# A change to a kernel

A Trainium2 kernel in Tile. Each change is traced through the code before it is run; then its result is given, and at the end why.

## The inputs

From the reference program:

~~~python
D_MODEL = 1024
BATCH = 1
SEQ = 1024
DEPTH = 1
DEC_BATCH = 8
DEC_SEQ = 4
PAST_LEN = 8192
PAGE_SIZE = 128
M_HEADS = 4
M_DK = D_MODEL // 8
M_DV = D_MODEL // 8
M_WIDTH = M_HEADS * M_DV
M_CHUNK = 128
A_HEADS = 8
A_KV_HEADS = 2
A_GROUP = A_HEADS // A_KV_HEADS
A_HEAD_DIM = 64
A_WIDTH = A_HEADS * A_HEAD_DIM
A_KV_WIDTH = A_KV_HEADS * A_HEAD_DIM
WINDOW = 128
ROT_DIM = A_HEAD_DIM // 4
ROPE_THETA = 500000.0
NORM_EPS = 1e-6
IN_SIZES = (M_HEADS * M_DK, M_HEADS * M_DK, M_WIDTH, M_HEADS, M_HEADS, M_WIDTH, M_WIDTH,
            A_WIDTH, A_KV_WIDTH, A_KV_WIDTH, A_WIDTH, D_MODEL, D_MODEL)
IN_COLS = sum(IN_SIZES)
kernel_name = 'hybrid_mlstm_swa_sink_step'
_drawn_inputs = setup_inputs
def setup_inputs(seed: int = 0) -> dict:
    key = jax.random.key(seed)
    ks = jax.random.split(key, 24)
    f32 = jnp.float32
    cw = min(WINDOW, PAST_LEN)
    nrm = lambda k, shape, s: jax.random.normal(k, shape, f32) * s
    b_f = jnp.linspace(3.0, 6.0, M_HEADS, dtype=f32)[None, :] + nrm(ks[17], (DEPTH, M_HEADS), 0.1)
    return {
        'x_prompt': nrm(ks[0], (BATCH, SEQ, D_MODEL), 1.0),
        'x_sample': nrm(ks[1], (DEC_BATCH, DEC_SEQ, D_MODEL), 1.0),
        'state_C': nrm(ks[2], (DEPTH, DEC_BATCH, M_HEADS, M_DK, M_DV), 1.0),
        'state_n': nrm(ks[3], (DEPTH, DEC_BATCH, M_HEADS, M_DK), 1.0),
        'state_m': jax.random.uniform(ks[4], (DEPTH, DEC_BATCH, M_HEADS), f32, 0.0, 2.0),
        'cache_k': nrm(ks[5], (DEPTH, DEC_BATCH, cw, A_KV_HEADS, A_HEAD_DIM), 1.0),
        'cache_v': nrm(ks[6], (DEPTH, DEC_BATCH, cw, A_KV_HEADS, A_HEAD_DIM), 1.0),
        'c_prompt': nrm(ks[7], (BATCH, D_MODEL), 1.0),
        'c_sample': nrm(ks[8], (DEC_BATCH, D_MODEL), 1.0),
        'w_ada': nrm(ks[9], (DEPTH, D_MODEL, 3 * D_MODEL), 0.5 * D_MODEL ** -0.5),
        'b_ada': nrm(ks[10], (DEPTH, 3 * D_MODEL), 0.02),
        'g_norm': 1.0 + nrm(ks[11], (DEPTH, D_MODEL), 0.02),
        'w_in': nrm(ks[12], (DEPTH, D_MODEL, IN_COLS), D_MODEL ** -0.5),
        'b_igate': nrm(ks[13], (DEPTH, M_HEADS), 0.1) - 1.0,
        'b_fgate': b_f,
        'g_mnorm': 1.0 + nrm(ks[14], (DEPTH, M_WIDTH), 0.02),
        'sinks': nrm(ks[15], (DEPTH, A_HEADS), 1.0),
        'w_m_out': nrm(ks[16], (DEPTH, M_WIDTH, D_MODEL), M_WIDTH ** -0.5),
        'w_a_out': nrm(ks[18], (DEPTH, A_WIDTH, D_MODEL), A_WIDTH ** -0.5),
        'w_out': nrm(ks[19], (DEPTH, D_MODEL, D_MODEL), D_MODEL ** -0.5),
        'g_final': 1.0 + nrm(ks[20], (D_MODEL,), 0.02),
    }
def setup_inputs(seed=0):
    import zlib
    import numpy as np
    out = dict(_drawn_inputs(seed))
    spreads = {}
    factors = {}
    for name, (base, spread) in spreads.items():
        noise = np.random.default_rng([zlib.crc32(name.encode()), seed]).standard_normal(out[name].shape)
        drawn = base * np.exp(spread * noise) if base else spread * noise
        out[name] = __import__('jax').numpy.asarray(drawn.astype(out[name].dtype))
    for name, factor in factors.items():
        out[name] = (out[name] * factor).astype(out[name].dtype)
    return out
~~~

## The kernel

This version passes the check below. Parts that the changes do not touch are left out, as marked.

~~~python
from contextlib import ExitStack, contextmanager
import numpy as np
import concourse.bacc as bacc
import concourse.bass as bass
import concourse.tile as tile
from concourse import mybir
from concourse.bass_utils import run_bass_kernel_spmd
F32 = mybir.dt.float32
F32R = mybir.dt.float32r
I32 = mybir.dt.int32
BF16 = mybir.dt.bfloat16
AF = mybir.ActivationFunctionType
# ... lines 13 to 17 left out
SEQ = 1024
NB = 8
# ... lines 20 to 23 left out
NH = 4
# ... lines 25 to 94 left out
class Side:
    def __init__(self, each, limits, quiet):
        self.each, self.free = each, {}
        self.now, self.last, self.quiet, self.products = 0.0, 0.0, quiet, 0
        self.streams = {n: {"max": m, "gap": g, "wait": [], "live": [], "next": 0.0} for n, (m, g) in limits.items()}
    def add(self, stream, gen, banks=""):
        self.streams[stream]["wait"].append((gen, banks))
    def begin(self, st):
        gen, banks = st["wait"].pop(0)
        st["live"].append([gen, self.now, banks, 0])
        st["next"] = self.now + st["gap"]
    def step(self, item):
        try:
            lag, banks, *turns = next(item[0])
            item[1:] = self.now + lag, banks, sum(turns)
# ... lines 110 to 113 left out
    def tick(self, visit=False):
        self.each()
        for st in self.streams.values():
            if st["wait"] and len(st["live"]) < st["max"] and self.now >= st["next"]:
                self.begin(st)
        held, used = [], set()
        self.used = used
        visit = visit or self.now >= self.last + self.quiet
        for item in sorted((i for st in self.streams.values() for i in st["live"]), key=lambda i: i[1]):
            banks = set(item[2])
            if self.now < item[1] or used & banks or (banks and not visit) or any(self.now < self.free.get(b, 0) for b in banks):
                continue
            used |= banks
            for b in banks:
                self.free[b] = self.now + (6.0 if "+" in banks else HOLD[b])
            if item[3]:
                held.append((item, self.now))
                self.now += 0.11 * item[3]
                continue
            n = self.products
            self.step(item)
            if self.products > n:
                self.last = self.now
        now = self.now
        for item, self.now in held:
            self.step(item)
            self.last = max(self.last, self.now)
        self.now = now
    def until(self, done):
        while not done():
            self.now += 0.1
            self.tick()
    def finish(self, *names):
        for n in names:
            st = self.streams[n]
            while st["wait"] or st["live"]:
# ... lines 150 to 152 left out
                self.now = max(self.now, item[1])
                self.step(item)
def body(tc, a):
    nc = tc.nc
    with ExitStack() as ctx:
        cp = ctx.enter_context(tc.tile_pool(name="cp", bufs=1))
        sp = ctx.enter_context(tc.tile_pool(name="sp", bufs=1))
        ps = ctx.enter_context(tc.tile_pool(name="ps", bufs=1, space=PSUM))
        dp = ctx.enter_context(tc.tile_pool(name="dp", bufs=1, space=DRAM))
# ... lines 162 to 167 left out
        def po(shape, name):
            return ps.tile(shape, F32, tag="o", bufs=2, name=name)
        def ht(shape, name, dt=F32):
            return sp.tile(shape, dt, tag="half", bufs=50, name=name)
        def sm(shape, name, bufs=3, dt=F32):
# ... lines 173 to 178 left out
        def in_order(ins, eng="PE"):
            i = getattr(ins, "ins", ins)
            no_sync(i, [last[eng]] if eng in last else [])
            last[eng] = i
        class Ordered:
            def __init__(self, eng, name):
                self.eng, self.name, self.on, self.late, self.before, self.behind = eng, name, True, False, None, []
            def __getattr__(self, op):
                f = getattr(self.eng, op)
# ... lines 188 to 210 left out
        V, S, G = Ordered(nc.vector, "V"), Ordered(nc.scalar, "S"), Ordered(nc.gpsimd, "G")
        G.on = False
        free = []
        due = []
        def store(out, in_):
            due.append((side.now + 8.0, out, in_))
        def stores(src=None):
            for e in list(due):
                if e[0] <= side.now or (src is not None and e[1].tensor is src):
                    due.remove(e)
                    issue(*e[1:])
        def dma(out, in_, late=False):
            stores(in_.tensor)
            issue(out, in_, late)
        paced = []
        def issue(out, in_, late=False, eng=None):
            ins = (eng or nc.sync).dma_start(out, in_)
            ins = getattr(ins, "ins", ins)
            if eng is None and paced:
                no_sync(ins, [last["PE"]])
            if late:
                no_sync(ins, free)
                free.clear()
            free.append(ins)
        side = Side(stores, {"m": (2, 35.0), "a": (5,8.0), "x": (2, 0.0), "s": (1, 0.0), "g": (1, 0.0)}, 1.5)
        def mm(out, lhsT, rhs, start, stop, share=1, more=False):
            n = int(np.prod(rhs.shape[1:]))
            side.now += max(n, 250) / 2400 if rhs.dtype == F32R else max(n * 4 // share, 128) / 2400
            side.products += 1
            in_order(nc.tensor.matmul(out, lhsT, rhs, start=start, stop=stop, skip_group_check=more))
        def tr(out, in_, idn):
            side.now += 0.11
            side.products += 1
            in_order(nc.tensor.transpose(out, in_, idn))
        def recip_sqrt(half, shape, name):
# ... lines 246 to 249 left out
            for _ in range(3):
# ... lines 251 to 270 left out
        def load_x(p, k0, k1, ts):
            for k in range(k0, k1):
                ts.append(ht([128, 512], f"x{p}_{k}"))
                issue(ts[-1], a["xT"][:, p, k], eng=nc.scalar if p == 0 and k % 2 else None)
# ... lines 275 to 277 left out
        issue(small, a["small"])
# ... lines 279 to 301 left out
        def quarter(x, shape, name, dt=F32):
            return sp.tile(shape, dt, tag=x, bufs=1, name=f"{name}_{x}")
        def ada_load(chunk, name, home=None):
# ... lines 305 to 310 left out
            for k in range(KT):
                raws.append(ht([128, 512], f"adar_{name}{k}"))
# ... lines 313 to 320 left out
        def ada_rows(raws, name, mS):
            acc = pb([128, 512], f"ada_{name}")
            yield from ada_products(raws, acc)
            S.copy(mS, acc)
# ... lines 325 to 335 left out
        def tokens_done(k0, n=2):
            def f(tp):
                k = slice(k0, k0 + n)
# ... lines 339 to 343 left out
        def ada_halves(raws):
            mS = ht([128, 512], "adas_q0")
            accs = [f([128, 256], f"ada_q0{i}") for i, f in enumerate((pb, po))]
            for ks in (range(6), range(6, KT)):
                for i, acc in enumerate(accs):
# ... lines 349 to 351 left out
                    if k == KT - 1:
                        S.copy(mS[:, i * 256:i * 256 + 256], acc)
# ... lines 354 to 373 left out
        def x_sq(cols, j, p, ks, on_v=(), apart=KT):
# ... lines 375 to 381 left out
            for k in ks:
                if k == 0:
                    sums[p] = po([128, 512], f"xs{p}")
# ... lines 385 to 394 left out
                if k == min(apart, KT) - 1:
                    total = ht([128, 512], "xsum")
                    S.copy(total, sums[p])
# ... lines 398 to 433 left out
        def h_part(k, p):
            x = xT[p][k]
            hi, lo = h_hi(k, *PARTS[p]), h_lo(k, *PARTS[p])
            if k < 2:
                y = xT[p][k] = ht([128, 512], f"y{p}_{k}")
# ... lines 439 to 444 left out
            else:
                S.activation(x, x, AF.Identity, bias=B[:, k, 0:1], scale=A[:, k, 0:1])
                (S.copy if k < 6 else V.tensor_copy)(hi, x)
            V.tensor_tensor(lo, x, hi.bitcast(F32), op=ALU.subtract)
        def h_samples(ks):
            eng = G if ks[0] else V
            ks = slice(ks[0], ks[-1] + 1)
            xv = xS[:, ks].rearrange("p k (b t) -> p k b t", t=NT)
            for i, m in enumerate((A, B)):
                eng.tensor_tensor(xv, xv, m[:, ks, 1:9].unsqueeze(3).to_broadcast((128, ks.stop - ks.start, NB, NT)),
                                  op=(ALU.mult, ALU.add)[i])
            hi, lo = (f(ks, SEQ, NS) for f in (h_hi, h_lo))
            eng.tensor_copy(hi, xS[:, ks])
            eng.tensor_tensor(lo, xS[:, ks], hi.bitcast(F32), op=ALU.subtract)
        def granule(name, tag, bufs, dt=F32):
# ... lines 460 to 462 left out
        def weights(src, kn, name, late=False):
            raws = []
            for i in range(kn // 4):
                raws.append(raw_tile(f"wr_{name}_{i}"))
                dma(raws[-1], src[:, 4 * i:4 * i + 4], late)
            return raws, name
        def split4(raw, name, eng=V, by=S):
            hi, lo = granule(f"wh_{name}", "wh", 4, F32R), granule(f"wl_{name}", "wl", 4, F32R)
            (by.copy if by is S else by.tensor_copy)(hi, raw)
            eng.tensor_tensor(lo, raw, hi.bitcast(F32), op=ALU.subtract)
            return hi, lo
        def split_weights(raws, name, eng):
            with behind(S, emptied if name[:2] == "mk" else []):
                parts = [split4(raw, f"{name}_{i}", eng) for i, raw in enumerate(raws)]
            return tuple((lambda k, w=w: w[k // 4][:, k % 4]) for w in zip(*parts))
        banks = [pg]
        def piece(w, rh, rl, kn, name, p, evac):
            wh, wl = w
            c0, n = PIECES[p]
            banks.append(banks.pop(0))
            acc = banks[-1]([128, 384], f"g_{name}{p}")
            o = acc[:, :n]
            for k in range(kn):
# ... lines 486 to 488 left out
                if k < kn - 1:
                    side.tick()
            evac(p, acc, c0, n)
            emptied[:] = [S.before]
            side.tick()
        hs, emptied = {}, []
        def h_hi(k, c0, n, x="h"):
            ks = k
            if isinstance(k, slice):
                k, ks = k.start, slice(k.start % 4, (k.stop - 1) % 4 + 1)
# ... lines 499 to 509 left out
        def prefetch(n, eng=V):
            if n is not None and n not in ready:
                if n not in loaded:
                    preload(n)
                ready[n] = split_weights(*loaded.pop(n), eng)
# ... lines 515 to 537 left out
        def gate_piece(w, zg, p):
            n = PARTS[p][1]
            acc = (pb, pb, po)[p]([128, 512], f"gg{p}")
# ... lines 541 to 543 left out
            zg.append(ht([128, 512], f"zg{p}"))
            S.copy(zg[p][:, :n], acc[:, :n])
# ... lines 546 to 684 left out
        at = {}
# ... lines 686 to 691 left out
            at["qpad"] = cp.tile([128, NB, 2, 4, NT], F32, name="qpad")
            G.memset(at["qpad"], 0.0)
            at["kTs"] = cp.tile([128, NS], F32, name="kTs")
            at["vns"] = cp.tile([128, 128], F32, name="vns")
            G.memset(at["vns"], 0.0)
        kD, vnD = dp.tile([128, SEQ], F32, name="kD"), dp.tile([128, 8, 128], F32, name="vnD")
        qD = [dp.tile([128, SEQ], F32, name=f"qD{g}") for g in range(4)]
        def rope_load(p):
            c0, n = PIECES[p]
            cs = ht([128, 384], f"cos{p}")[:, :n], ht([128, 384], f"sin{p}")[:, :n]
            for i in range(2):
                dma(cs[i], a["rope"][:, i, c0:c0 + n])
            return cs
        def rope(x, cs, n, dst, dram, c0, eng=None):
            t = ht([128, 384], "ropet")[:, :n]
            V.stream_shuffle(t, x, shuf)
            V.tensor_tensor(t, t, cs[1], op=ALU.mult)
            V.tensor_tensor(x, x, cs[0], op=ALU.mult)
            m = min(n, SEQ - c0)
            V.tensor_tensor(dst[:, :m], x[:, :m], t[:, :m], op=ALU.add)
            if eng:
                issue(dram[:, c0:c0 + m], dst[:, :m], eng=eng)
            else:
                store(dram[:, c0:c0 + m], dst[:, :m])
            return t
        half_rows = slice(0, 64), slice(64, 128)
        def ev_ak(p, acc, c0, n):
            k = ht([128, 384], "kr")[:, :n]
            S.copy(k, acc[:, :n])
            at["kl"] = ht([128, 384], "krr")
            t = rope(k, at["rope"][p], n, at["kl"], kD, c0)
            if p == 2:
                V.tensor_tensor(at["kTs"], k[:, 256:288], t[:, 256:288], op=ALU.add)
        def ev_av(p, acc, c0, n):
            at["vT"].append(ht([128, 384], f"vT{p}"))
            S.copy(at["vT"][p][:, :n], acc[:, :n])
        def kv_turn():
            kl, kTs, vT, kns, vns = at.pop("kl"), at["kTs"], at.pop("vT"), ht([128, 128], "kns")[:NS], at["vns"]
            for p, n in enumerate((3, 3, 2)):
                tp = pb([128, 3, 128], f"vtp{p}")
                for j in range(n):
                    tr(tp[:, j], vT[p][:, j * 128:(j + 1) * 128], ident)
                vn = ht([128, 3, 128], f"avn{p}")
                S.copy(vn[:, :n], tp[:, :n])
                dma(vnD[:, 3 * p:3 * p + n], vn[:, :n])
                if p < 2:
                    yield 4.0, "b"
            dma(a["v_p"], vn[:, 1])
            tp = pb([128, 3, 128], "kvtp")
            tr(tp[:, 0], kl[:, 128:256], ident)
            tr(tp[:NS, 1], kTs, ident)
            tr(tp[:NS, 2], vT[2][:, 256:288], ident)
            kn = ht([128, 128], "kl")
            V.tensor_copy(kn, tp[:, 0])
            V.tensor_copy(kns, tp[:NS, 1])
            V.tensor_copy(vns[:NS], tp[:NS, 2])
            dma(a["k_p"], kn)
            dma(a["k_s"][0:124], a["cache_k"][4:128])
            dma(a["v_s"][0:124], a["cache_v"][4:128])
            dma(a["k_s"][124:128].rearrange("t b e -> b t e"), kns)
            dma(a["v_s"][124:128].rearrange("t b e -> b t e"), vns[:NS])
        heads_done, samples_done, units_done, products_done, plain_ends = [], [], [], [], []
        oD = [dp.tile([128, SEQ], F32, name=f"oD{g}") for g in range(4)]
        osm = cp.tile([128, NH, NS], F32, name="osm")
        yaD = [dp.tile([128, T], F32, name=f"yaD{g}") for g in range(4)]
        sc_bank = [pa, "a"]
        def unit(g, b0):
            sink = at["sink"]
            los = [128 if b == 0 else 0 for b in (b0, b0 + 1)]
            n0 = 1 if b0 == 0 else 0
            qv, kv_ = ht([128, 4, 128], "uqv"), ht([128, 4, 128], "ukv")
            q, kT = qv[:, 0:2].rearrange("p c e -> p (c e)"), kv_[:, 0:3].rearrange("p c e -> p (c e)")
            vn = kv_[:, 3], qv[:, 2], qv[:, 3]
            dma(kT[:, n0 * 128:], kD[:, (b0 - 1 + n0) * 128:(b0 + 2) * 128])
            dma(q, qD[g][:, b0 * 128:b0 * 128 + 256])
            dma(qv[:, 2:4], vnD[:, b0:b0 + 2])
            if b0:
                dma(vn[0], vnD[:, b0 - 1])
            yield 12.0, sc_bank[1]
            p = [ht([128, 2, 256], f"p{kv}") for kv in range(2)]
            mx = sm([128, 4], "mx", 3)
            scs = [sc_bank[0]([128, 2, 256], f"sc{g}_{b0}_{kv}") for kv in range(2)]
            for i, lo in enumerate(los):
# ... lines 775 to 780 stand in the diff
                                           ALU.add, ALU.max, accum_out=mx[:, 2 * kv + i:2 * kv + i + 1])
            nmx = sm([128, 8], "nmx", 3)
            V.tensor_scalar(nmx[:, 0:4], mx, -1.0, None, op0=ALU.mult)
            v2 = lambda t: t.rearrange("p (k i) -> p k i", i=2)
            V.tensor_tensor(v2(nmx[:, 4:8]), sink[:, :, g:g + 1].to_broadcast((128, 2, 2)), v2(mx), op=ALU.subtract)
            yield 2.5, ""
            den = sm([128, 4], "den", 3)
            S.activation(nmx[:, 4:8], nmx[:, 4:8], AF.Exp)
            for kv in range(2):
                for i, lo in enumerate(los):
                    j = 2 * kv + i
                    S.activation(p[kv][:, i, lo:], p[kv][:, i, lo:], AF.Exp, bias=nmx[:, j:j + 1],
                                 accum_out=den[:, j:j + 1])
            yield 3.0, ""
            V.tensor_tensor(den, den, nmx[:, 4:8], op=ALU.add)
            V.reciprocal(den, den)
            for kv in range(2):
                for i, lo in enumerate(los):
                    j = 2 * kv + i
                    if kv:
                        S.activation(p[kv][:, i, lo:], p[kv][:, i, lo:], AF.Copy, scale=den[:, j:j + 1])
                    else:
                        V.tensor_scalar(p[kv][:, i, lo:], p[kv][:, i, lo:], den[:, j:j + 1], None, op0=ALU.mult)
            yield 7.6, "b", 2 * (4 - n0)
            pT = [t.rearrange("p i (j e) -> p (i j) e", e=128) for t in p]
            for kv in range(2):
                pt = (pb, pb if "o" in side.used else po)[kv]([128, 4, 128], f"pt{g}_{b0}_{kv}")
                for j in range(n0, 4):
                    tr(pt[:, j], p[kv][:, j // 2, j % 2 * 128:j % 2 * 128 + 128], ident)
                if kv:
                    V.tensor_copy(pT[kv][:, n0:], pt[:, n0:])
# ... lines 812 to 828 stand in the diff
                q = ht([128, 384], "aq")[:, :n]
                S.activation(q, acc[:, :n], AF.Copy, scale=0.125)
                t = rope(q, cs[p], n, ht([128, 384], "aqr"), qD[g], c0, None if g else nc.gpsimd)
                if p == 2:
                    v3 = lambda x, r: x[r, 256:288].rearrange("p (b t) -> p b t", t=NT)
                    for kv, r in enumerate(half_rows):
                        V.tensor_tensor(at["qpad"][r, :, kv, g], v3(q, r), v3(t, r), op=ALU.add)
            job(("aq", g), ev_q)
            for b0 in (0, 2, 4, 6):
                side.add("a", unit(g, b0))
        def sample_attention():
            qpad, vns, kTs = at["qpad"], at["vns"], at["kTs"]
            kc, vc = ([ht([128, 4, 128], f"{n}{u}") for u in range(2)] for n in ("kc", "vc"))
            smask = ht([128, 2, WIN + NS], "smask")
            sinkr = cp.tile([128, 1], F32, name="sinkr")
            for u in range(2):
                dma(kc[u], a["cache_k"][:, 4 * u:4 * u + 4])
                dma(vc[u], a["cache_v"][:, 4 * u:4 * u + 4])
            dma(smask, a["smask"])
            dma(sinkr, a["sink_rows"])
            yield 12.0, "b"
            for u in range(2):
                tq = pb([128, 4, 128], f"kctp{u}")
                for j in range(4):
                    tr(tq[:, j], kc[u][:, j], ident)
                S.copy(kc[u], tq)
                yield 3.0, "b" if u == 0 else "o"
            sc = po([128, 2, WIN + NS], "scs")
            for u in range(2):
                for w in range(4):
                    b = u * 4 + w
                    qb = qpad[:, b].rearrange("p k g t -> p (k g t)")
                    r = slice(32 * w, 32 * w + 32)
                    mm(sc[r, u, 0:WIN], qb, kc[u][:, w], start=True, stop=True)
                    mm(sc[r, u, WIN:], qb, kTs, start=True, stop=True)
            p = ht([128, 2, WIN + NS], "ps")
            mx = cp.tile([128, 2], F32, name="mxs")
            for u in range(2):
                V.tensor_tensor_reduce(p[:, u], sc[:, u], smask[:, u], 1.0, sinkr, ALU.add, ALU.max,
                                       accum_out=mx[:, u:u + 1])
            nmx = cp.tile([128, 4], F32, name="nmxs")
            V.tensor_scalar(nmx[:, 0:2], mx, -1.0, None, op0=ALU.mult)
            V.tensor_scalar(nmx[:, 2:4], nmx[:, 0:2], sinkr, None, op0=ALU.add)
            den = cp.tile([128, 2], F32, name="dens")
            for u in range(2):
                S.activation(p[:, u], p[:, u], AF.Exp, bias=nmx[:, u:u + 1], accum_out=den[:, u:u + 1])
            S.activation(nmx[:, 2:4], nmx[:, 2:4], AF.Exp)
            V.tensor_tensor(den, den, nmx[:, 2:4], op=ALU.add)
            V.reciprocal(den, den)
            for u in range(2):
                V.tensor_scalar(p[:, u], p[:, u], den[:, u:u + 1], None, op0=ALU.mult)
            yield 10.0, "b", 4
            pt = pb([128, 4, 128], "pts")
            for u in range(2):
                tr(pt[:, u], p[:, u, 0:WIN], ident)
                tr(pt[:, 2 + u], p[:, u, NS:], ident)
            pT = kc[0]
            G.memset(pT[:, 2:4], 0.0)
            S.copy(pT[:, 0:2], pt[:, 0:2])
            V.tensor_copy(pT[:NS, 2:4], pt[WIN - NS:, 2:4])
            yield 7.0, "o"
            o = po([128, 2, 128], "os")
            for u in range(2):
                for w in range(4):
                    r = slice(32 * w, 32 * w + 32)
                    mm(o[r, u], pT[:, u, r], vc[u][:, w], start=True, stop=False, share=4)
                for w in range(4):
                    r = slice(32 * w, 32 * w + 32)
                    mm(o[r, u], pT[:, 2 + u, r], vns, start=False, stop=True, share=4)
            S.copy(p[:, :, 0:128], o)
            yield 4.0, "b"
            ot = pb([128, 2, 128], "ost")
            for u in range(2):
                tr(ot[:, u], p[:, u, 0:128], ident)
            for u in range(2):
                v4 = lambda t: t.rearrange("p (w k g t) -> p w k g t", k=2, g=4, t=NT)
                for kv, r in enumerate(half_rows):
                    V.tensor_copy(osm[r, :, 16 * u:16 * u + 16].rearrange("p g (w t) -> p w g t", t=NT), v4(ot[r, u])[:, :, kv])
            samples_done.append("a")
# ... lines 908 to 922 left out
        def head_jobs(h):
            q, k, v = mD[h]
            def keep(dst, smp, scale, eng):
                def ev(p, acc, c0, n):
                    t = ht([128, 384], f"mk{h}")[:, :n]
                    if eng == "v":
# ... lines 929 to 932 left out
                    issue(dst[:, c0:c0 + m], t[:, :m], eng=nc.scalar)
# ... lines 934 to 936 left out
            for n, dst, smp, scale in (("mq", q, qs, float(128 ** -0.5)), ("mk", k, ks, 1.0), ("mv", v, vs, 1.0)):
# ... lines 938 to 940 left out
                if i == -1:
                    plain_ends.append(True)
                    side.finish("g")
                    sc_bank[:] = po, "o+"
                    side.streams["a"]["max"] = 3
# ... lines 946 to 949 left out
        def head_part(h, n):
            parts_done[h] += n
            if parts_done[h] == 6:
                side.add("m", head(h))
        mD = [[dp.tile([128, SEQ], F32, name=f"{n}D{h}") for n in "qkv"] for h in range(NH)]
        def head(h):
# ... lines 956 to 958 left out
            def load(p):
                cs = GROUPS[p]
                c0, w = cs[0] * 128, len(cs) * 128
                w_[p] = [ht([128, 512], f"h{n}{h}_{p}") for n in "qkv"]
# ... lines 963 to 983 left out
            def stage_a(p):
# ... lines 985 to 989 left out
                tk = pb([128, 3, 128], f"tk{h}_{p}")
                for i in range(m):
                    tr(tk[:, i], blk(k, i), ident)
                tv = pb([128, 3, 128], f"tv{h}_{p}")
                for i in range(m):
                    tr(tv[:, i], blk(v, i), ident)
                S_ = po([128, 3, 128], f"S{h}_{p}")
                for i in range(m):
                    mm(S_[:, i], blk(k, i), blk(q, i), start=True, stop=True)
                vn, ns = t129(v), t129(e_)
                S.copy(vn[:, :m, 0:128], tv[:, :m])
                G.memset(vn[:, :m, 128:129], 1.0)
# ... lines 1002 to 1004 left out
                w_[p] = k, vn, et, qw, ns
            def stage_b(p):
                cs = GROUPS[p]
                m, j0 = len(cs), h * 8 + cs[0]
                kn, vn, et, qw, ns = w_[p]
                Un = po([128, 3, 129], f"U{h}_{p}")
                for i in range(m):
                    mm(Un[:, i], kn[:, i * 128:i * 128 + 128], vn[:, i], start=True, stop=True)
                chain = [C[0]]
                for i, c in enumerate(cs):
# ... lines 1015 to 1019 left out
                    chain.append(Cn)
                C[0] = chain[-1]
                w_[p] = vn, et, qw, chain, ns
            def stage_c(p):
                cs = GROUPS[p]
                m, j0 = len(cs), h * 8 + cs[0]
                vn, et, qw, chain, ns = w_[p]
                num = po([128, 3, 129], f"n{h}_{p}")
                for i, c in enumerate(cs):
                    mm(num[:, i], et[:, i], vn[:, i], start=True, stop=(c == 0))
                    if c:
                        mm(num[:, i], qw[:, i], chain[i], start=False, stop=True)
                S.copy(ns[:, :m], num[:, :m])
# ... lines 1033 to 1049 left out
            def stage_d(p):
# ... lines 1051 to 1054 left out
                ty = (pb, pb, po)[p]([128, 3, 128], f"ty{h}_{p}")
# ... lines 1056 to 1059 left out
                issue(yhD[h][:, c0:c0 + w], y, eng=nc.gpsimd)
# ... lines 1061 to 1072 left out
            heads_done.append(h)
            if h == 2:
                at["n0"], at["n1"] = (cp.tile([128, NH, NB], F32, name=n) for n in ("n0", "n1"))
                dma(at["n0"], a["state_n"])
                for i in range(NH):
                    side.add("s", sample_head(i), "ob")
        tails = []
        def sample_head(h):
# ... lines 1081 to 1083 left out
            vn, et, ns4 = z[:NS, 128:257], z[:NS, 257:289], z[:, 289:418]
            G.memset(z[:, 128:289], 0.0)
            Cs = [ht([128, 3, 129], f"Cs{h}_{i}") for i in range(3)]
            bs = [slice(i, min(i + 3, NB)) for i in (0, 3, 6)]
            ns_ = [b.stop - b.start for b in bs]
            for c, b, m in zip(Cs, bs, ns_):
                dma(c[:, :m, 0:128], a["state_C"][h][:, b])
                G.tensor_copy(c[:, :m, 128], at["n0"][:, h, b])
# ... lines 1092 to 1095 left out
            S.copy(kn[0:32], tk[:NS, 0])
            S.copy(kn[32:64], tk[:NS, 0])
            V.tensor_tensor(kn[64:96], tk[:NS, 0], kn[0:32].bitcast(F32), op=ALU.subtract)
            V.tensor_copy(vn[:, 0:128], tk[:NS, 1])
            G.memset(vn[:, 128:129], 1.0)
            S_ = po([128, NS], f"sS{h}")
# ... lines 1102 to 1112 left out
            for b, m in zip(bs, ns_):
# ... lines 1114 to 1117 left out
                V.tensor_tensor(vf[:, :m * 129].rearrange("p (b e) -> p b e", e=129), vn.unsqueeze(1).to_broadcast((NS, m, 129)),
                                wm[:, b].unsqueeze(2).to_broadcast((NS, m, 129)), op=ALU.mult)
                V.tensor_copy(vm[64:96, :w], vf[:, :w])
                vms.append((vf, vm, w))
            yield 3.0, ""
            V.tensor_tensor(et, et, S_[:NS], op=ALU.mult)
            for vf, vm, w in vms:
                S.copy(vm[0:32, :w], vf[:, :w])
# ... lines 1126 to 1129 left out
            num = po([128, 129], f"sn{h}")
# ... lines 1131 to 1134 left out
            S.copy(ns4, num)
# ... lines 1136 to 1139 left out
            for i, (c, b, m) in enumerate(zip(Cs, bs, ns_)):
                up = (pb, pb, po)[i]([128, 388], f"sU{h}_{i}")
# ... lines 1142 to 1145 left out
            tails.append((h, ns4))
# ... lines 1147 to 1149 left out
            tot = po([128, 2, 129], f"st{h}")
            w = C_END - C_S32
            for i, (_, n4) in enumerate(tails):
                mm(tot[:w, i], cst[:, C_S32:C_END], n4, start=True, stop=True)
            nw = z[:, 0:258].rearrange("p (m e) -> p m e", e=129)
            S.copy(nw[:w], tot[:w])
# ... lines 1156 to 1171 left out
            for i, (g, _) in enumerate(tails):
                V.tensor_scalar(gs[:, g], ty[:, i, 0:NS], gmn[:, g:g + 1], None, op0=ALU.mult)
                samples_done.append(g)
            tails.clear()
            if h == NH - 1:
                store(a["n_s"], at["n1"])
        def split(src, his, los, cols, k, eng=V):
            for i, c in enumerate(cols):
# ... lines 1180 to 1182 left out
                S.copy(hi, raw)
                eng.tensor_tensor(lo, raw, hi.bitcast(F32), op=ALU.subtract)
        PCOLS = [slice(c0, c0 + n) for c0, n in PIECES]
        HALF = slice(0, 512), slice(512, SEQ)
        taD, tmD = ([dp.tile([128, T], F32, name=f"{n}{d}") for d in range(KT)] for n in ("taD", "tmD"))
        gates_of = {}
        def gated(n):
            if n is not None:
                gates_of[n] = tt = []
                for p, (c0, w) in enumerate(PIECES):
                    tt.append(ht([128, 384], f"tg{n[0]}{n[1]}_{p}"))
# ... lines 1194 to 1208 left out
        def block_load(names, k):
            ts = []
            for kh, th in names:
                ts.append(ht([128, 512], f"hb{kh}{th}_{k}"))
                dma(ts[-1], hD[:, 4 * kh + k, HALF[th]])
            return ts
        def block_split(n, k, t):
            hi, lo = blocks[n][k]
            S.copy(hi, t)
            V.tensor_tensor(lo, t, hi.bitcast(F32), op=ALU.subtract)
        def block_tiles(n, k):
            blocks[n].append(tuple(ht([128, 512], f"{n}{x}{k}", F32R) for x in "hl"))
        def sum_blocks():
# ... lines 1222 to 1236 left out
            formed.append("t2")
# ... lines 1238 to 1246 left out
            for k in range(4):
# ... lines 1248 to 1251 left out
                if k < 2:
                    ts.append(load(k + 2))
                yield 1.5, ""
            formed.append("t1")
# ... lines 1256 to 1261 left out
        class Pair:
# ... lines 1263 to 1267 left out
            def load(self):
                for c, n in enumerate(self.names):
                    for kh in range(2):
                        t = self.raw[c, kh] = raw_tile(f"wr_{n[0]}{n[1]}_{kh}")
                        dma(t, a["w1"][JOBS[n]][:, 4 * kh:4 * kh + 4])
            def samples(self):
# ... lines 1274 to 1279 left out
                S.copy(self.sums, acc)
# ... lines 1281 to 1288 left out
            def split(self, i):
                r = self.raw
                t = {1: r[0, 0], 2: r[0, 1], 3: r[0, 1], 4: r[1, 1], 5: r.get("s1"), 6: r[0, 0], 7: r[1, 0]}[i]
                self.w[i] = split4(t, f"p{self.name}_{i}_")
# ... lines 1293 to 1316 left out
        class head_in:
            names = lambda i: paired[i]
            ahead = lambda self, i: None
            def evac(self, c, th, *src):
# ... lines 1321 to 1328 left out
                issue(mD[h]["mq mk mv".split().index(n)][:, HALF[th]], t, eng=nc.scalar)
# ... lines 1330 to 1347 left out
        class query_gate:
            names = lambda i: (("az", 2 * i), ("az", 2 * i + 1))
            def ahead(self, i):
                if i in (5, 6, 2, 7):
                    c, th = {5: (0, 0), 6: (1, 1), 2: (0, 1), 7: (1, 0)}[i]
                    ahead(self, (c, th), oD[2 * self.i + c], th)
# ... lines 1354 to 1373 left out
                self.held[c, th] = (silu_of if c else tanh_of)(self, src, f"hg{c}")
                if (1 - c, th) in self.held:
                    g, z = self.held.pop((0, th)), self.held.pop((1, th))
                    V.scalar_tensor_tensor(z, g, 1.0, z, op0=ALU.add, op1=ALU.mult)
                    V.tensor_tensor(z, z, self.held.pop(th), op=ALU.mult)
                    store(ymD[self.i][:, HALF[th]], z)
            def samples(self, o):
                h = self.i
                t = sm([128, 2, NS], "gts", 2)
                S.activation(t, o, AF.Tanh, scale=0.5)
                V.scalar_tensor_tensor(t[:, 1], t[:, 1], 1.0, o[:, 1], op0=ALU.add, op1=ALU.mult)
                V.scalar_tensor_tensor(t[:, 0], t[:, 0], 1.0, t[:, 1], op0=ALU.add, op1=ALU.mult)
                V.tensor_tensor(t[:, 0], t[:, 0], gs[:, h], op=ALU.mult)
                store(ymD[h][:, SEQ:T], t[:, 0])
        def block_products(jobs, hook):
            flat = [(0, 1)]
            for n in range(len(jobs)):
                nx = [(n + 1, 1)] if n + 1 < len(jobs) else []
                flat += [(n, i) for i in (5, 6, 2, 7)] + nx if n else [(n, 6), (n, 2), (n, 7)] + nx + [(n, 5)]
                flat += [(n, 3), (n, 4)]
            def split_ahead(j):
                if j < len(flat):
                    jobs[flat[j][0]].split(flat[j][1])
            bank = lambda pool, name: pool([128, 512], name)
            jobs[0].load()
            yield
            jobs[0].samples()
            split_ahead(0)
            jobs[0].first_sums()
            split_ahead(1)
            yield
            def filled(pool, name, src, n):
                b = bank(pool, name)
                if n == 0:
                    mm(b, wh[:, 0], blocks["b11"][0][0], start=True, stop=True)
                S.copy(b, src)
                return b
            X, W, Y, Z, NX = None, None, None, None, None
            for j, (n, i) in enumerate(flat):
                job_ = jobs[n]
                nxt = jobs[n + 1] if n + 1 < len(jobs) else None
                hook(n, i)
                if i == 3 and not nxt:
                    job_.samples_end()
                job_.kind.ahead(job_, i)
                if i == (5 if n else 6) and nxt:
                    nxt.load()
                split_ahead(j + 2)
                if i == 1:
                    o = NX = bank(pg, "bx")
                elif i == 5:
                    o = Z = bank(pa, "bz")
                else:
                    o = {2: X, 3: W, 4: Y, 6: W, 7: Y}[i]
                new = i in (1, 5)
                wh, wl = job_.w.pop(i)
                for k in range(4):
                    bh, bl = blocks[OPERANDS[i]][k]
                    mm(o, wh[:, k], bh, start=(new and k == 0), stop=False, more=not new)
                    mm(o, wh[:, k], bl, start=False, stop=False, more=not new)
                    mm(o, wl[:, k], bh, start=False, stop=(k == 3), more=not new)
                    if k < 3 and j:
                        side.tick()
                if i == 6:
                    Y = filled(pa, "by", W, n)
                elif i == 2:
                    job_.done(0, 0, X)
                    gated_ = [job_.weighted] if job_.kind is query_gate else []
                elif i == 5:
                    p5 = ht([128, 512], "p5")
                    S.copy(p5, Z)
                elif i == 3:
                    job_.done(0, 1, p5, W)
                elif i == 4:
                    job_.done(1, 0, Y)
                if i == (7 if n else 5):
                    job_.done(1, 1, p5, Y)
# ... lines 1451 to 1456 stand in the diff
                        nxt.first_sums()
                if i == 7 and nxt and nxt.kind not in (head_in, gate):
                    nxt.first_sums(gated_)
                if j == 0 or (i == 3 and nxt):
                    X = NX
                    W = filled(pg, "bw", X, j)
                side.tick(j == 0)
        order += [("ak", 0), ("av", 0)] + [("aq", g) for g in range(4)]
        inner = [(n, h) for h in range(NH) for n in ("mq", "mk", "mv")]
        paired = list(zip(inner[4::2], inner[5::2]))
        order += inner[:4]
        order += [None] + [("w_mo", d) for d in range(KT)]
        ya = {n: {} for n in ("b11", "b21", "b22", "t1", "t2", "t3", "t4")}
        ut, ymt = [], []
        u = lambda k, c0, n: ut[k // 2 % 2][:, k // 4 * 2 + k % 2, c0:c0 + n]
        ymx = [lambda k, c0, n, x=x: ymt[x][:, k, c0:c0 + n] for x in range(2)]
        def att_sums(k):
            def part(n, t):
                if n in ROOM:
                    hi, lo = [y[:, ROOM.index(n), 512 * k:512 * k + 512] for y in ymt]
                else:
                    hi, lo = [ht([128, 512], f"ya{n}{x}{k}", F32R) for x in "hl"]
                ya[n][k] = hi, lo
                S.copy(hi, t)
                (G if (n, k) in ASIDE else V).tensor_tensor(lo, t, hi.bitcast(F32), op=ALU.subtract)
            ts = []
            for i, f in ((k, 0), (2 + k, 1), (k, 1), (2 + k, 0)):
                ts.append(ht([128, 512], "yr"))
                dma(ts[-1], yaD[i][:, HALF[f]])
            b11, b22, b12, b21 = ts
            yield 6.0, ""
            src = {"b11": b11, "t2": b11, "b21": b21, "t4": b21, "b22": b22, "t3": b22, "t1": b12}
            less = {"t3": (b22, b12), "t1": (b12, b11), "t4": (b21, b11)}
            for n in (("b22", "t3", "b21", "b11", "t1", "t2", "t4"), ("b11", "b22", "t3", "t1", "t2", "b21", "t4"))[k]:
                while n in ROOM and not ymt:
                    yield 0.3, ""
                if n in less:
                    x, y = less[n]
                    V.tensor_tensor(x, x, y, op=ALU.subtract)
                elif n == "t2":
                    V.tensor_tensor(b11, b11, b22, op=ALU.add)
                part(n, src[n])
                yield LAG, ""
        LAG = 1.8
        ROOM = "b11", "t1"
        ASIDE = [(n, k) for n in ("b22", "b21", "t3") for k in range(2)]
        class AttPair:
            HOMES = {1: ("A", 0), 5: ("A", 2), 6: ("B", 0), 2: ("B", 2), 7: ("C", 0), 3: ("C", 2), 4: ("D", 0)}
            def __init__(self, i):
                self.i, self.w, self.g = i, {}, {}
            def load(self):
                self.raw = [raw_tile(f"wr_ao{2 * self.i + c}") for c in range(2)]
                for c in range(2):
                    dma(self.raw[c], a["w_ao"][2 * self.i + c])
            def gates(self):
                self.tt = {}
                for c, th in ((0, 0), (1, 1), (0, 1), (1, 0)):
                    self.tt[c, th] = t = ht([128, 512], "tga")
                    dma(t, taD[2 * self.i + c][:, HALF[th]])
                self.ts = sm([128, 2, NS], "gts", 2)
                for c in range(2):
                    dma(self.ts[:, c], taD[2 * self.i + c][:, SEQ:T])
            def samples(self):
                acc = pb([128, 128], "smpa")
                for k in range(2):
                    for j in range(4):
                        mm(acc[32 * j:32 * j + 32], c32[:, 2 * (j % 2) + k], self.raw[j // 2][:, 2 * (j % 2) + k],
                           start=(k == 0), stop=(k == 1), share=4)
                self.sums = ht([128, 128], "smps")
                S.copy(self.sums, acc)
            def samples_end(self):
                us = ut[self.i % 2][:, self.i // 2 * 2:self.i // 2 * 2 + 2, SEQ:T]
                V.scalar_tensor_tensor(us, self.ts, 1.0, halves_sum(self.sums), op0=ALU.add, op1=ALU.mult)
            def first_sums(self):
                (r0, r1), s = self.raw, raw_tile("ws1")
                V.tensor_tensor(s[:, 0:2], r1[:, 0:2], r1[:, 2:4], op=ALU.add)
# ... lines 1533 to 1535 left out
            def split(self, i):
# ... lines 1537 to 1542 left out
                S.copy(hi, t)
# ... lines 1544 to 1551 left out
        def att_products():
# ... lines 1553 to 1576 left out
            for j, (n, i) in enumerate(flat):
# ... lines 1578 to 1603 left out
                for k in range(2):
                    side.until(lambda: k in ya[OPERANDS[i]])
# ... lines 1606 to 1609 left out
                    side.tick()
                def copy_of(pool, name, src):
# ... lines 1612 to 1614 left out
                    S.copy(t, src)
# ... lines 1616 to 1626 left out
                elif i == 5:
                    p5 = ht([128, 512], "p5")
                    S.copy(p5, Z)
# ... lines 1630 to 1638 left out
        def run(gen):
            for _ in gen:
                pass
        steps = lambda g, n: [next(g, None) for _ in range(n)]
# ... lines 1643 to 1661 left out
        raws1 = {n: [raw_tile(f"wr_{n[0]}0_{i}") for i in range(2)] for n in order[:2]}
# ... lines 1663 to 1666 left out
        def first_cast(n, i, by=S):
            hi, lo = (granule(f"{t}_{n[0]}0_{i}", t, 4, F32R) for t in ("wh", "wl"))
            (by.copy if by is S else by.tensor_copy)(hi, raws1[n][i])
            parts1[n].append((hi, lo))
# ... lines 1671 to 1679 left out
        adas.append(tokens_ada(3))
# ... lines 1681 to 1695 left out
        S.copy(kept[0], rows[0])
# ... lines 1697 to 1700 left out
        acc = [(pg([128, 384], "g_ak0"), po([128, 384], "g_av0")),
               (po([128, 384], "g_ak1"), pg([128, 384], "g_av1")),
               (pa([128, 384], "g_ak2"), pa([128, 384], "g_av2"))]
        for q, kk in enumerate(two):
# ... lines 1705 to 1724 left out
            if q == 0:
                steps(adas[1], 1)
                S.copy(kept[1], rows[1])
# ... lines 1728 to 1752 left out
        for p, (c0, n) in enumerate(PARTS):
# ... lines 1754 to 1758 left out
        side.add("m", gates(gp, zg, gbias), "")
        side.add("a", kv_turn(), "b")
        V.on = S.on = False
        paced.append(True)
        gbD, gsD = dp.tile([1, D], F32, name="gbD"), dp.tile([4 * NS, D // 4], F32, name="gsD")
        def ada_gate():
            for j in range(2):
                cj = slice(j * 512, (j + 1) * 512)
                raws = []
                for k in range(KT):
                    raws.append(ht([128, 512], f"adar_ga{j}{k}"))
# ... lines 1770 to 1775 left out
                side.now += 4 * 512 / 2400
                side.products += 4
                yield 2.0, "b"
                was = side.now
# ... lines 1780 to 1782 left out
                side.now = was + 4 * 512 / 2400
# ... lines 1784 to 1793 left out
        def out_weights():
            def keep(n, k, t):
                parts = [ht([128, 512], f"wos{x}", F32R) for x in "hl"]
                S.copy(parts[0], t)
# ... lines 1798 to 1802 left out
                for d, x in zip(woD[n, k], parts):
                    due.append((side.now + 4.0, d, x.bitcast(F32)))
            for k in KA:
# ... lines 1806 to 1815 left out
                for kk in (k, k + 2):
                    for f in range(2):
                        raws.append(ht([128, 512], f"wor{k}{f}"))
# ... lines 1819 to 1848 left out
        def hook(n, i):
            if n == 0 and i in (6, 5):
                side.until(lambda: {6: "t2", 5: "t1"}[i] in formed)
            if i == 6:
                if pairs[n].kind is query_gate:
                    side.until(lambda: len(units_done) == 16)
                side.until(lambda: len(samples_done) >= {head_in: 0, gate: 0, query_gate: 1, head_gate: pairs[n].i + 2}[pairs[n].kind])
            if (n, i) == (OUT_WEIGHTS, 6):
                side.add("g", out_weights())
            if (n, i) in LOADS:
                side.add("x", att_sums(LOADS.index((n, i))))
            if n == len(pairs) - 1:
                next(att, None)
            if n == len(pairs) - 2:
                paced.clear()
            if (n, i) == (10, 7):
                begun.append(4)
# ... lines 1866 to 1869 left out
        side.add("g", ada_gate())
        side.add("x", sum_blocks())
# ... lines 1872 to 1874 left out
        side.add("s", sample_attention(), "b")
        for h in range(NH):
            head_jobs(h)
        products_done.append(True)
        blocks["b11"], blocks["b21"], blocks["b22"] = block(0, 0), block(1, 0), block(1, 1)
        for _ in work:
            pass
        for _ in att:
            pass
        side.finish("x")
        begun.append(5)
        banks[:] = [pg, pg, pa, pa]
        class Rows:
# ... lines 1888 to 1890 left out
            def split(self, n, src):
                hi, lo = self.w[n] = [granule(f"u{self.i}{t}{n}", t, 4, F32R) for t in ("wh", "wl")]
                S.copy(hi, src)
# ... lines 1894 to 1923 left out
        def weights_out(n):
            for _ in range(n):
# ... lines 1926 to 1932 left out
        for d in range(KT):
            if d == KT - 1:
                side.finish("g")
# ... lines 1936 to 1960 left out
        def rows_out(tb, xb, r, by=V):
            yo = a["y_p"][tb * 128:tb * 128 + 128]
            for c, eng in zip(HALF[::-1], (by, V if by is not None else S)):
                if eng is V:
# ... lines 1965 to 1967 left out
                issue(yo[:, c], xb[:, c], eng=nc.scalar if eng is S and by is S else None)
# ... lines 1969 to 1972 left out
        def sample_rows():
            raws = [misc[m][:, c] for m in (1, 7) for c in HALF]
            acc = po([128, 512], "fo8")[:, :256]
# ... lines 1976 to 1979 left out
            def products(q):
# ... lines 1981 to 1985 left out
            for q in range(3):
                products(q)
                load(q + 1)
                yield
            products(3)
# ... lines 1991 to 1995 left out
        def copied(src, name, pool=None, c=slice(0, 512), new=None):
# ... lines 1997 to 1999 left out
            S.copy(t, src[:, c])
            return t
        rows8 = sample_rows()
        V.on = S.on = G.on = True
# ... lines 2004 to 2006 left out
        for i, r in enumerate(blocks_of_rows):
# ... lines 2008 to 2040 left out
            Y = [copied(W, f"foY{c0}", pb if c0 else pa, slice(c0, c0 + n), r.w[6] if c0 or i == 0 else None) for c0, n in parts]
# ... lines 2042 to 2050 left out
            def seventh(ps=(0, 1)):
                for y, (c0, n) in list(zip(Y, parts))[ps[0]:ps[-1] + 1]:
                    r.product(7, y, False, c0, n)
                    add_row(xb[1], slice(512 + c0, 512 + c0 + n), y)
# ... lines 2055 to 2076 left out
        def scaled_half(tb, x, c, r):
            S.activation(x[:, c], x[:, c], AF.Copy, scale=r)
            issue(a["y_p"][tb * 128:tb * 128 + 128, c], x[:, c])
# ... lines 2080 to 2084 left out
        issue(a["y_s"], y8)
# ... lines 2086 to 2096 left out
        add_row(xb[1], slice(0, 256), Y[0])
# ... lines 2098 to 2101 left out
        add_row(xb[1], slice(256, 512), Y[1])
# ... lines 2103 to 2122 left out
    tiles = lambda m, kn: m.reshape(kn, 128, -1, 128).transpose(2, 1, 0, 3)
# ... lines 2124 to 2163 left out
def unpack(r):
    kv = lambda t: np.ascontiguousarray(t.transpose(1, 0, 2)).reshape(1, NB, 128, 2, 64)
    f = np.ascontiguousarray
    return (
# ... lines 2168 to 2171 left out
        kv(r["k_s"]), kv(r["v_s"]),
# ... lines 2173 to 2178 left out
~~~

## The check

Each version is built for the chip and then run in the instruction-level simulator with its race detector on. The run must end, and the outputs must be finite and agree with the reference within bounds. A version can fail by a data race, a semaphore race, a deadlock, NaN or inf, wrong values, a read of memory that it has not written, or a refusal by the build. The simulator fills memory that was never written with NaN and refuses most reads of bytes that still belong to an earlier tile. Tile gives a tile its slot at its first write; tiles of one tag take their slots in the order in which the code first writes them, while other ready work may be reordered; a deadlock over slots is found when the kernel is built.

## Change 1, to the kernel above

~~~diff
--- before.py
+++ after.py
@@ -775,6 +775,7 @@
                 qc, kc = slice(i * 128, i * 128 + 128), slice(i * 128 + lo, i * 128 + 256)
                 for kv, r in enumerate(half_rows):
                     mm(scs[kv][:, i, lo:], q[r, qc], kT[r, kc], start=True, stop=True, share=2)
+            values_now()
             for kv in range(2):
                 for i, lo in enumerate(los):
                     V.tensor_tensor_reduce(p[kv][:, i, lo:], scs[kv][:, i, lo:], amask[:, lo:], 1.0, sink[:, kv, g:g + 1],
@@ -812,17 +813,31 @@
                 else:
                     S.copy(pT[kv][:, n0:], pt[:, n0:])
             yield 5.0, "o"
-            oT = po([128, 2, 128], f"oT{g}_{b0}")
-            for j in range(n0, 4):
-                i, hf = divmod(j, 2)
-                for kv in range(2):
-                    r = slice(64 * kv, 64 * kv + 64)
-                    mm(oT[r, i], vn[i + hf][:, r], pT[kv][:, j], start=(hf == 0 or b0 + i == 0), stop=(hf == 1))
-            c0 = b0 * 128
-            o = qv[:, 0:2].rearrange("p c e -> p (c e)")
-            S.copy(o, oT.rearrange("p c e -> p (c e)"))
-            issue(oD[g][:, c0:c0 + 256], o, eng=nc.gpsimd)
+            due_values.append((g, b0, n0, vn, pT, qv))
+            side.now, n = unit_products(n0), 2 * (4 - n0)
+            side.products += n
             units_done.append((g, b0))
+        due_values = []
+        def unit_products(n0):
+            now = side.now
+            for _ in range(2 * (4 - n0)):
+                now += 128 * 4 / 2400
+            return now
+        def values_now():
+            was, n = side.now, side.products
+            for g, b0, n0, vn, pT, qv in due_values:
+                oT = po([128, 2, 128], f"oT{g}_{b0}")
+                for j in range(n0, 4):
+                    i, hf = divmod(j, 2)
+                    for kv in range(2):
+                        r = slice(64 * kv, 64 * kv + 64)
+                        mm(oT[r, i], vn[i + hf][:, r], pT[kv][:, j], start=(hf == 0 or b0 + i == 0), stop=(hf == 1))
+                c0 = b0 * 128
+                o = qv[:, 0:2].rearrange("p c e -> p (c e)")
+                S.copy(o, oT.rearrange("p c e -> p (c e)"))
+                issue(oD[g][:, c0:c0 + 256], o, eng=nc.gpsimd)
+            due_values.clear()
+            side.now, side.products = was, n
         def queries(g):
             cs = at["rope"]
             def ev_q(p, acc, c0, n):
@@ -1451,6 +1466,7 @@
                 if i == (2 if n else 7) and nxt:
                     job_.samples_end()
                     nxt.samples()
+                    values_now()
                     side.free["b"] = side.now + HOLD["b"]
                     side.tick(True)
                     if nxt.kind in (head_in, gate):
~~~

### Trace

1. The diff, hunk by hunk.
- Hunk 1 (`unit`, after the score matmuls): adds `values_now()`. It touches PSUM tag "o" (`po`, `bufs=2`), beside `scs` from `sc_bank[0]`.
- Hunk 2: the value products leave `unit`. The unit appends `(g, b0, n0, vn, pT, qv)` to `due_values`, advances `side.now` and `side.products`, and appends to `units_done`. `values_now` holds the old body: `oT`, the matmuls, `S.copy` into `qv[:, 0:2]`, the DMA to `oD[g]`.
- Hunk 3 (`block_products`): adds `values_now()` after `nxt.samples()` at `i == (2 if n else 7)`.

2. Names. `unit` is a generator that runs after `due_values` and `values_now` are defined in `body`, so the closures resolve. The loop in `values_now` binds `g, b0, n0, vn, pT, qv` locally, and the calling unit keeps its own.

3. Clock. The old loop ran `range(n0, 4)` × 2 matmuls, 8 (6 for `b0 == 0`). `rhs` is `pT[kv][:, j]` with n = 128 and `share=1`, so each adds 512/2400, which `unit_products` repeats. `values_now` restores `side.now` and `side.products`. The Python schedule of all streams is therefore unchanged and only the emission point of the value products moves.

4. The moved body. For `b0 = 0`: j = 1 gives i = 0, hf = 1, start and stop true; j = 2 gives i = 1, hf = 0, start; j = 3 accumulates. For `b0 = 6`: j = 0..3 use `vn[0]`, `vn[1]`, `vn[1]`, `vn[2]`. kv selects partitions 0-63 or 64-127, which are different quadrants. Group i = 0 stops before i = 1 starts in the bank. The parts of `vn` and `pT` that the value matmuls read were written earlier in the same unit, and their "half" tiles are released only after the last accessor, so they stay live until the flush. Operands, engines and indices match the removed block.

5. Does `oT` find a slot of tag "o" in hunk 1? Before `sc_bank[:] = po, "o+"`, `scs` come from `pa`, and `oT` only adds a short-lived tile of tag "o". After that line, `scs = [sc_bank[0]([128, 2, 256], ...) for kv in range(2)]` takes two tiles of tag "o". Each is 2·256·4 = 2048 bytes, one bank, so both slots are taken. The code order is then:
- score matmuls write `scs[0]` and `scs[1]`;
- `values_now()` writes `oT`, a third tile of the tag;
- `V.tensor_tensor_reduce` reads `scs[kv]` and so frees them.

`oT` waits for a release of `scs[0]`, which needs two VectorE reduces. These read `scs`, `amask` and `sink` and write fresh `p[kv]` ("half") and `mx`. None depends on `oT` by data. `in_order` chains the PE only: scores, then values. `V.on = S.on = False` is set before these streams start, so the reduces are not chained behind `S.copy(o, oT...)` by the printed lines. The body of `Ordered.__getattr__` is left out. Ready work may be reordered, so the reduce can run first and free the slot.

6. Does the reduce itself wait for a slot? `p[kv]` needs a slot of "half" (`bufs=50`). A finished unit now holds `qv`, `kv_` and two `p`, 4 tiles, until the next flush. If all 50 are taken, `p` waits for a release that may need the pending value matmuls, which wait for `scs`, which waits for `p`: a cycle. The live count of "half" cannot be formed from the printed lines, so this deadlock is possible and not shown.

7. Who writes `oD` before its first read? `units_done.append((g, b0))` formerly followed `issue(oD[g][:, c0:c0 + 256], o, ...)`. Now it follows only the append to `due_values`. There are 16 units, 4 groups × `b0` in (0, 2, 4, 6), added in order, so (3, 6) begins last. A unit flushes the list only at its own score step. The last unit's score step precedes its own append, and precedes the appends of any units still live beside it (`max` = 3). So at least (3, 6), and perhaps (3, 4) and (3, 2), is left to hunk 3.

8. The reads. `query_gate.ahead` at i in (5, 6, 2, 7) calls `ahead(self, (c, th), oD[2 * self.i + c], th)` with (0,0), (1,1), (0,1), (1,0). The wait `side.until(lambda: len(units_done) == 16)` stands in `hook` at `i == 6`. For n > 0, `flat` runs 5, 6, 2, 7. In each trip the order is `hook`, `kind.ahead`, the products, then hunk 3 at i = 2. For the first `query_gate` pair (`self.i = 0`, groups 0 and 1):
- i = 5 reads `oD[0]` half 0, before any wait;
- i = 6 waits for 16 units, then reads `oD[1]` half 1;
- i = 2 reads `oD[0]` half 1, then flushes;
- i = 7 reads `oD[1]` half 0.

These belong to units 1 to 8. Each is appended before later units reach their score step: with at most 5 live, unit 14 begins only after 9 have finished, though not necessarily the first 9. Units share the same lags and begin in order, so units 1 to 8 are flushed by the scores of units 14 to 16, before the wait ends. The i = 5 read needs units (0,0) and (0,2), the first two; hunk 3 of any preceding pair flushes them as well.

9. The second `query_gate` pair reads `oD[2]` and `oD[3]`, including columns 768-1023 of `oD[3]` at its i = 6. All 16 units were appended by the first pair's i = 6. The first pair's i = 2 then reaches hunk 3, whose condition `nxt` holds because a pair follows, and empties the list. The DMA writes are traced before the second pair's reads, and `oD` is a DRAM pool tile whose dependencies Tile tracks. This closes provided the pair with `self.i = 0` comes first. The list `pairs` is left out.

10. Hunk 3, slots and banks. The accumulators X, W, Y, Z come from `pg` and `pa`, so `oT` takes no slot from them. Up to three `oT` are written in turn, each freed by its own `S.copy`. The following `side.tick(True)` may let a stream take "o" at once, since `side.free["o"]` is not updated; that costs a wait only. The printed `po` tiles in `stage_a` to `stage_c` show no yield between write and read. `sc` and `o` in `sample_attention` are read before the next yield. `S_` in `sample_head` is held across `yield 3.0, ""`, which takes one slot and leaves the other for `oT`.

11. Races. The `S.copy` overwrites `qv[:, 0:2]`, last read by the score matmuls, and Tile orders that WAR. The value matmuls use all 128 rows and write two column halves of a tile of their own, so no row-tile bank sharing is added. No explicit semaphore is changed.

12. Weighing. No fault is certain on the printed lines. A slot deadlock at build (steps 5 and 6) ranks first among the possible ones, and an early read of `oD` (steps 8 and 9) second. The riskiest new access is the write of `oT` while both `scs` hold tag "o". It is closed by `V.on = S.on = False` and by reduces that do not depend on `oT`. The last units are closed by `values_now()` at i = 2 of the first `query_gate` pair. The forecast is a pass, with moderate confidence.

Verdict before the run: it passes the check (chance of passing: 60 in 100).

### Result

The version deadlocked.

~~~text
DeadlockException: Deadlock detected!
Tile wm_6373 (needed by I-6374, InstTensorScalarPtr from kernel.py::189) is waiting for a slot of tag 'wm' (without tag= or offset=, a tile's tag is its name) of pool 'sp' (bufs=2); all of that tag's slots are held by wm_5519, wm_5852.
Tile bw_3343 (needed by I-3344, InstTensorCopy from kernel.py::189) is waiting for a slot of tag 'g' of pool 'ps' (bufs=2); all of that tag's slots are held by bw_3026, bx_3292.
Tile et_3284 (needed by I-3286, InstDMACopy from kernel.py::227) is waiting for a slot of tag 'half' of pool 'sp' (bufs=50); all of that tag's slots are held by et_2460, et_2800, et_3071, hk0_2_3279, hk1_0_3066, hq0_2_3278, hv0_1_2796, hv0_2_3280, hv1_0_3067, p0_2835, p0_2966, p0_3138, p1_2836, p1_2967, p1_3139, p5_3136, qw_2801, qw_3072, smps_3229, t2h0_889, t2h1_1119, t2h2_1396, t2h3_1713, t2l0_890, t2l1_1120, t2l2_1397, t2l3_1714, t3h0_887, t3h1_1117, t3h2_1394, t3h3_1711, t3l0_888, t3l1_1118, t3l2_1395, t3l3_1712, t4h0_891, t4h1_1121, t4h2_1398, t4h3_1715, t4l0_892, t4l1_1122, t4l2_1399, t [cut]
Tile wh_phead_in3_1__3475 (needed by I-3477, InstTensorCopy from kernel.py::189) is waiting for a slot of tag 'wh' of pool 'sp' (bufs=4); all of that tag's slots are held by wh_phead_in2_2__3395, wh_phead_in2_5__3305, wh_phead_in2_6__3345, wh_phead_in2_7__3451.
Tile oT2_6_3416 (needed by I-3417, InstMatmult from kernel.py::240) is waiting for a slot of tag 'o' of pool 'ps' (bufs=2); all of that tag's slots are held by sc3_4_0_3410, sc3_4_1_3411.
If the tiles on a line above must be live at the same time, raise bufs= for their tag or give some of them another tag.
  line 2192, in kernel: nc = build(d)
  line 2177, in build: with tile.TileContext(nc) as tc:
~~~

## Trying a fix

Steps 5 and 6: `oT2_6_3416` waits for "o", held by `sc3_4_0_3410` and `sc3_4_1_3411`; their reduces need fresh `p` slots behind `et_3284` in full "half" (50), which deferred tiles help fill. Flushing before `scs` lets the values release theirs first.

~~~diff
--- before.py
+++ after.py
@@ -771,4 +771,5 @@
             p = [ht([128, 2, 256], f"p{kv}") for kv in range(2)]
             mx = sm([128, 4], "mx", 3)
+            values_now()
             scs = [sc_bank[0]([128, 2, 256], f"sc{g}_{b0}_{kv}") for kv in range(2)]
             for i, lo in enumerate(los):
@@ -776,5 +777,4 @@
                 for kv, r in enumerate(half_rows):
                     mm(scs[kv][:, i, lo:], q[r, qc], kT[r, kc], start=True, stop=True, share=2)
-            values_now()
             for kv in range(2):
                 for i, lo in enumerate(los):
~~~

The message shows the queue reached the (3, 4) scores, so value products put before them can take tag "o", finish without a new "half" tile, and release four. Each `oT` needs one slot, freed by its copy. Finished units still keep four "half" tiles until a flush, so a later overflow of the 50 slots remains the main risk. A pass is somewhat more likely than not. Chance of passing: 66 in 100.

The patched version passed the check.

The run confirms that flushing before `scs` clears the reported cycle; it does not count the free "half" slots, and the patched version was not run on a chip. The patch cures the fault for the check. It gives up issuing a unit's scores ahead of the deferred values. "Finished units still keep four" is false for `b0 == 0`: three, since `vn[0]` goes unread there.

## Why change 1 failed

The check's rule decides the case: a tile gets its slot at its first write, and tiles of one tag are first written in code order. A slot frees only after its holder's last access, so a full tag can close a cycle that has no data edge.

Before the change, `oT` came after `yield 5.0, "o"`, in a step of its own. The matmuls that let go of a unit's "half" tiles never stood between the write and the read of another unit's `scs`.

Here `oT2_6_3416` waits for a slot held by the `scs` of unit (3, 4). Their reduces must first write that unit's `p`, which queues behind `et_3284` in the full tag "half". The tiles of unit (2, 6) in that tag are let go only after the value matmuls that write `oT2_6_3416`. The message names the two ends of this cycle; the wait of the reduces for `p` is read from the code order.

On a chip. The build stops while the instructions are being ordered, so no program exists and nothing reaches a chip.

The trace in hindsight. Step 6 wrote out the real cycle but left it "possible and not shown". Step 12 then declared the write of `oT` "closed by `V.on = S.on = False` and by reduces that do not depend on `oT`". That is false: those points remove only the ordering and data edges of step 5, not the slot edge of step 6. Step 5's "the reduce can run first" assumed a free "half" slot, and ignored that `p` also queues behind earlier tiles of the tag.

The exact count needs lines left out. The printed code still showed both "o" slots held while a third was requested, and four "half" tiles (three for `b0 == 0`) kept longer per finished unit. It also showed `side.streams["a"]["max"] = 3` set beside the switch to `po`. An open cycle that no line closes should have led to a forecast of deadlock. Step 6's "4 tiles" is one too many for a unit with `b0 == 0`, whose `kv_` is last read by the score matmuls.

The second suspected fault, an early read of `oD`, rests on lines that the patched version keeps; it passed the simulator, which settles nothing about the chip.

To carry over. When deferred work is flushed between the write and the read of tiles that fill a tag which that work also needs, check whether the reader first writes a tile of another bounded tag whose slots the deferred work still holds, or queues there behind tiles that wait for those slots. A slot cycle of that kind is not closed by showing that no data or ordering edge exists.
